# A change to a kernel

A Trainium2 kernel in raw Bass. Each change is traced through the code before it is run; then its result is given, and at the end why.

## The inputs

From the reference program:

~~~python
D_MODEL = 1024
BATCH = 1
SEQ = 512
DEPTH = 4
CHUNK = 64
N_META = 16
N_MIXERS = 3
N_POOL_LAYERS = (DEPTH + 2) // 3
N_DIFF_LAYERS = (DEPTH + 1) // 3
N_CONV_LAYERS = DEPTH // 3
POOL_WINDOWS = (2, 4, 8, 16)
POOL_GROUP = D_MODEL // len(POOL_WINDOWS)
DA_HEADS = 8
DA_HEAD_DIM = D_MODEL // (2 * DA_HEADS)
Q_BLOCK = 128
REL_BUCKETS = 32
REL_MAX_DIST = 128
CONV_WIDTH = 31
FFN_HIDDEN = ((8 * D_MODEL + 3 * 256 - 1) // (3 * 256)) * 256
RMS_EPS = 1e-6
LN_EPS = 1e-5
SUBLN_EPS = 1e-5
kernel_name = 'hybrid_pool_diffattn_conformer_trunk'
_drawn_inputs = setup_inputs
def setup_inputs(seed: int = 0) -> dict:
    key = jax.random.key(seed)
    ks = jax.random.split(key, 32)
    D, F = D_MODEL, FFN_HIDDEN
    return {
        'x': _normal(ks[0], (BATCH, SEQ, D), 1.0),
        'meta_tokens': _normal(ks[1], (N_META, D), 1.0),
        'norm_mix_g': 1.0 + _normal(ks[2], (DEPTH, D), 0.05),
        'norm_ffn_g': 1.0 + _normal(ks[3], (DEPTH, D), 0.05),
        'final_norm_g': 1.0 + _normal(ks[4], (D,), 0.05),
        'rel_bias_table': _normal(ks[5], (REL_BUCKETS, DA_HEADS), 0.5),
        'pool_w': _normal(ks[6], (N_POOL_LAYERS, len(POOL_WINDOWS), POOL_GROUP, POOL_GROUP), POOL_GROUP ** -0.5),
        'pool_b': _normal(ks[7], (N_POOL_LAYERS, D), 0.02),
        'pool_scale': 0.5 + _normal(ks[8], (N_POOL_LAYERS, D), 0.05),
        'attn_w_qkv': _normal(ks[9], (N_DIFF_LAYERS, D, 3 * D), D ** -0.5),
        'attn_w_o': _normal(ks[10], (N_DIFF_LAYERS, D, D), D ** -0.5),
        'attn_lambda_q1': _normal(ks[11], (N_DIFF_LAYERS, DA_HEAD_DIM), 0.1),
        'attn_lambda_k1': _normal(ks[12], (N_DIFF_LAYERS, DA_HEAD_DIM), 0.1),
        'attn_lambda_q2': _normal(ks[13], (N_DIFF_LAYERS, DA_HEAD_DIM), 0.1),
        'attn_lambda_k2': _normal(ks[14], (N_DIFF_LAYERS, DA_HEAD_DIM), 0.1),
        'attn_subln_g': 1.0 + _normal(ks[15], (N_DIFF_LAYERS, 2 * DA_HEAD_DIM), 0.05),
        'conv_w_in': _normal(ks[16], (N_CONV_LAYERS, D, 2 * D), D ** -0.5),
        'conv_b_in': _normal(ks[17], (N_CONV_LAYERS, 2 * D), 0.02),
        'conv_dw_w': _normal(ks[18], (N_CONV_LAYERS, CONV_WIDTH, D), CONV_WIDTH ** -0.5),
        'conv_dw_b': _normal(ks[19], (N_CONV_LAYERS, D), 0.02),
        'conv_ln_g': 1.0 + _normal(ks[20], (N_CONV_LAYERS, D), 0.05),
        'conv_ln_b': _normal(ks[21], (N_CONV_LAYERS, D), 0.02),
        'conv_w_out': _normal(ks[22], (N_CONV_LAYERS, D, D), D ** -0.5),
        'conv_b_out': _normal(ks[23], (N_CONV_LAYERS, D), 0.02),
        'ffn_w_gate': _normal(ks[24], (DEPTH, D, F), D ** -0.5),
        'ffn_w_up': _normal(ks[25], (DEPTH, D, F), D ** -0.5),
        'ffn_w_down': _normal(ks[26], (DEPTH, F, D), F ** -0.5),
    }
def setup_inputs(seed=0):
    import zlib
    import numpy as np
    out = dict(_drawn_inputs(seed))
    spreads = {}
    factors = {'conv_b_in': 6.062, 'conv_dw_b': 3.624, 'conv_ln_b': 6.416, 'conv_b_out': 4.35}
    for name, (base, spread) in spreads.items():
        noise = np.random.default_rng([zlib.crc32(name.encode()), seed]).standard_normal(out[name].shape)
        drawn = base * np.exp(spread * noise) if base else spread * noise
        out[name] = __import__('jax').numpy.asarray(drawn.astype(out[name].dtype))
    for name, factor in factors.items():
        out[name] = (out[name] * factor).astype(out[name].dtype)
    return out
~~~

## The kernel

This version passes the check below. Parts that the changes do not touch are left out, as marked.

~~~python
import itertools
import math
from contextlib import ExitStack
import numpy as np
import concourse.bass as bass
from concourse import mybir
F32 = mybir.dt.float32
F32R = mybir.dt.float32r
I32 = mybir.dt.int32
ALU = mybir.AluOpType
ACT = mybir.ActivationFunctionType
ds = bass.ds
P = 128
D = 1024
SEQ = 512
META = 16
TOK = META + SEQ
HALF = TOK // 2
# ... lines 19 to 21 left out
HEADS = 8
# ... lines 23 to 46 left out
QT = SEQ // P
RMS_EPS, LN_EPS, SUBLN_EPS = 1e-6, 1e-5, 1e-5
LAM_INIT = 0.8 - 0.6 * math.exp(-0.3 * 1)
SLOT = 1024
# ... lines 51 to 82 left out
ROWS = 50
# ... lines 84 to 108 left out
    cols, first = [], {}
    def phase(name, sizes):
        first[name] = len(cols)
# ... lines 112 to 139 left out
class Memory:
    def __init__(self, nc, ctx):
# ... lines 142 to 152 left out
        self.ident = new("ident", [P, P])
# ... lines 154 to 156 left out
        self.rstd = new("rstd", [P, TOK])
        self.sumsq = new("sumsq", [P, TOK])
        self.square = new("square", [P, TOK])
# ... lines 160 to 166 left out
        self.rms_eps = self.lam_s[:, 6:7]
# ... lines 168 to 207 left out
        self.bias = new("bias", [P, HEADS * TOK])
# ... lines 209 to 223 left out
        self.om_work = new("om_work", [P, P])
# ... lines 225 to 247 left out
        self.o_r = new("o_r", [P, 5])
# ... lines 249 to 253 left out
        self.o_diag_lo = self.w_lo[:, 2:4, EARLY * P:SLOT]
# ... lines 255 to 279 left out
        self.out_rows = new("out_rows", [P, QT, D])
        self.gain_rows = new("gain_rows", [P, D])
        self.out_squares = new("out_squares", [P, D])
class Semaphores:
    def __init__(self, sem):
# ... lines 285 to 301 left out
        self.lo_ready = sem("lo_ready")
        self.negated = sem("negated")
        self.cv_added = sem("cv_added")
        self.lo_added = [sem(f"lo_added{n}") for n in range(2)]
# ... lines 306 to 308 left out
        self.token_sums = sem("token_sums")
        self.diag_ready = sem("diag_ready")
        self.rstd_sums = sem("rstd_sums")
        self.rstd_ready = sem("rstd_ready")
        self.rooted = sem("rooted")
# ... lines 314 to 343 left out
        self.turned_hi = sem("turned_hi")
        self.turned_lo = sem("turned_lo")
        self.pv_done = sem("pv_done")
        self.o_copied = sem("o_copied")
        self.o_squares = sem("o_squares")
# ... lines 349 to 354 stand in the diff
        self.o_normed = sem("o_normed")
        self.o_hi_ready = sem("o_hi_ready")
        self.o_lo_ready = sem("o_lo_ready")
        self.qk_meta_copied = sem("qk_meta_copied")
        self.v_meta_copied = sem("v_meta_copied")
# ... lines 360 to 424 left out
def group_of(h):
    return GROUPS.get(h) if isinstance(h, int) else None
# ... lines 427 to 440 left out
def trunk(nc, a, out):
    cols, first = plan()
    tiles = len(cols)
    ctx = ExitStack()
    with ctx:
# ... lines 446 to 457 left out
        def halves(ap, half=HALF):
            return ap if half == SEQ else ap.rearrange("p (b n) -> p b n", b=2)
        def banks(b, half):
            return ps[:, b, 0:SEQ] if half == SEQ else ps[:, b:b + 2, 0:half]
# ... lines 462 to 484 left out
        def _(sp):
# ... lines 486 to 505 left out
            def free(off, i, per):
                if off >= SLOTS:
                    sp.wait_ge(s.lo_ready, off + i * per - SLOTS + 1)
# ... lines 509 to 529 left out
            def load_ffn(layer):
                wg, wu, wd = (a[name][layer] for name in ("ffn_w_gate", "ffn_w_up", "ffn_w_down"))
                part0, down0 = first[f"part{layer}"], first[f"down{layer}"]
                def load_product_pair(i, q):
                    f0 = HEAD_F + 2 * q
                    for slot, (w, f) in enumerate(((wg, f0 + 1), (wg, f0), (wu, f0 + 1), (wu, f0))):
                        if q in (0, 2 * MID_PARTS):
                            sp.wait_ge(s.lo_ready, i * 4 + (part0 + 2 * q + slot + 1))
# ... lines 538 to 603 left out
        def _(pool):
# ... lines 605 to 610 left out
            pool.affine_select(out=m.ident[:, :], in_=m.ident[:, :], compare_op=ALU.not_equal, fill=1.0, base=0,
# ... lines 612 to 633 left out
            diagonal = m.ident[:, :].rearrange("p (o c) -> p o c", o=1).to_broadcast([P, 4, P])
# ... lines 635 to 638 left out
            def sum_squares(r, hn):
                wait(pool, s.token_sums, r)
                wait(pool, s.rstd_ready, r)
# ... lines 642 to 647 left out
                with pool.Fori(0, NB) as d:
                    if r in SUMS_OF_SQUARES:
                        pool.wait_ge(s.square_ready, d + (squares_before(r) + 1))
                        square = blk({R_FFN1: m.o_square, R_FFN2: m.cv_square}.get(r, m.x_square), d)
                    else:
                        pool.wait_ge(s.h_ready, d + (NB * hn + 1))
                        pool.tensor_tensor(m.square[:, :], blk(m.h, d), blk(m.h, d), ALU.mult)
                        pool.drain()
                        square = m.square[:, :]
                    pool.tensor_tensor(m.sumsq[:, :], m.sumsq[:, :], square, ALU.add).then_inc(s.sumsq_ready, 1)
# ... lines 658 to 660 left out
            for i0, n, b in bucket_runs():
                last = pool.tensor_copy(m.rel[:, i0:i0 + n], m.table[:, b:b + 1].to_broadcast([HEADS, n]))
# ... lines 663 to 667 left out
            pool.dma_start(m.bias[:, :].rearrange("p (h n) -> p h n", h=HEADS),
# ... lines 669 to 672 left out
            pool.memset(m.om_work[:, :], 0.0)
# ... lines 674 to 676 left out
            for hd in range(HEADS):
                at = slice(hd * META, (hd + 1) * META)
                pool.dma_start(m.bias_meta[at, at],
                               bass.AP(rel_dram.tensor, hd * P * REL_PITCH - REL0, [[REL_PITCH - 1, META], [1, META]]))\
                    .then_inc(s.bias_in, 16)
            pool.wait_ge(s.bias_in, 16 * (1 + HEADS))
            for hd in range(HEADS):
                pool.memset(m.bias[0:CHUNK, hd * TOK + BIAS0 + CHUNK:(hd + 1) * TOK], MASKED)
            pool.drain()
            pool.tensor_copy(m.bias_cur[:, :], m.bias[:, 0:TOK]).then_inc(s.bias_cur_ready, 1)
            def row_factors(hd):
                x, r, t, v = m.o_x[:, :], m.o_r[:, :], m.o_t[:, :], m.o_v[:, :]
                pool.wait_ge(s.o_guessed, hd + 1)
                for step in range(2):
# ... lines 691 to 698 left out
                        pool.drain()
                        pool.tensor_scalar(t, t, 1.0, 1.875, ALU.mult, ALU.add)
                    else:
                        pool.tensor_scalar(t, t, -0.5, 1.5, ALU.mult, ALU.add)
# ... lines 703 to 710 stand in the diff
                    e.then_inc(s.o_diagonal, 1)
                    return
                pool.tensor_copy(m.o_r_hi[:, :], m.o_r[:, :])
# ... lines 714 to 719 stand in the diff
                row_factors(hd - 1)
            with pool.Fori(1, HEADS - 2) as hd:
                next_head(hd)
            for hd in (HEADS - 2, HEADS - 1):
                next_head(hd)
# ... lines 725 to 727 left out
                pool.wait_ge(s.cv_ready, c + 1)
                if c > 0:
                    pool.wait_ge(s.cv_added, 16 * c)
                pool.dma_start(m.cv_sum[:, :], blk(m.cv, c), accum_op=ALU.add).then_inc(s.cv_added, 16)
# ... lines 732 to 745 stand in the diff
                if c > 1:
                    add_channels(c - 2)
            add_channels(NB - 2)
            sum_squares(R_FFN2, H_CONV)
# ... lines 750 to 760 left out
        def _(pe):
# ... lines 762 to 779 left out
            def sum_squares(square):
                for j, d in enumerate(LN_SUMS):
# ... lines 782 to 785 left out
                    for n, t in enumerate((0, 128, 256, 384, TOK - P)):
                        at = j * 5 + n
                        mm = pe.matmul(ps[:, 7, at:at + P], blk(square, d, t, P), m.ones[:, :], start=True, stop=True)
# ... lines 789 to 795 left out
            def spread_rstd(r):
                pe.wait_ge(s.diag_ready, spreads(r) + 1)
                for hf in range(2):
                    mm = pe.matmul(ps[:, 6 + hf, 0:HALF], m.ones[:, :], m.square[:, hf * HALF:(hf + 1) * HALF],
                                   start=True, stop=True)
                mm.then_inc(s.rstd_sums, 1)
            def pool_layer(name, which, r, yn, hn):
                t0 = first[name]
                def rows_times_weights(i, groups=range(4)):
                    base = 2 * (i % 4)
                    rows = TILE_ROWS[i]
                    if i == 3 and r not in SUMS_OF_ROWS:
                        pe.wait_ge(s.rstd_ready, r + 1)
                    if i == 4:
                        pe.wait_ge(s.z_ready, TILES * which + 1)
                    for g in groups:
                        if i == 0:
                            pe.wait_ge(s.lo_ready, t0 + g + 1)
# ... lines 814 to 881 left out
            def pair_layer(name, n, e0, r, yn, hn, t0, half, conv=False, pooled=None):
                tile0 = first[name]
                def head_by_blocks():
# ... lines 885 to 899 left out
                    pe.wait_ge(s.lo_ready, tile0 + 2)
# ... lines 901 to 912 left out
                def pairs(i, head, pars=range(2)):
                    for par in pars:
# ... lines 915 to 921 left out
                        for c in range(2):
# ... lines 923 to 925 left out
                            if head and par == 1 and c == 1:
                                pe.wait_ge(s.rstd_ready, r + 1)
                            pe.wait_ge(s.lo_ready, i * 4 + (t + 1))
# ... lines 929 to 949 left out
            def out_layer(name, hn, x_hi, x_lo, split, per_round, ready, ready0, entry, t0=0, half=HALF):
                tile0 = first[name]
                per = per_round * len(split)
                def round_of(i, head):
                    for g in range(per_round):
# ... lines 955 to 960 left out
                        for c, n in enumerate(split):
                            t = tile0 + g * len(split) + c
                            pe.wait_ge(s.lo_ready, i * per + (t + 1))
# ... lines 964 to 973 left out
            def conv_out():
# ... lines 975 to 980 left out
                for g in range(4):
                    pe.wait_ge(s.lo_ready, tile0 + g + 1)
# ... lines 983 to 987 left out
                for g in range(NB):
                    if g >= 4:
                        pe.wait_ge(s.lo_ready, tile0 + g + 1)
# ... lines 991 to 993 left out
            def ffn(layer, r, yn, hn, t0=0, half=HALF, pooled=None):
# ... lines 995 to 1034 left out
                def part(i, j):
# ... lines 1036 to 1043 left out
                    for d in range(4):
                        if d % 2 == 0:
                            pe.wait_ge(s.lo_ready, i * 4 + (t + d // 2 + 1))
# ... lines 1047 to 1062 left out
                    for d in range(4, NB):
                        if d % 2 == 0:
                            pe.wait_ge(s.lo_ready, i * 4 + (t + d // 2 + 1))
                            pe.wait_ge(s.part_read, i * 4 + (parts0 + 4 * j + d // 2 - 1))
                        block_of(d, 0, 4)
                def down():
# ... lines 1069 to 1076 left out
                    for d in range(2):
                        pe.wait_ge((s.snaps, s.c11_ready)[d], 2 * done)
                        pe.wait_ge(s.lo_ready, down0 + d + 1)
# ... lines 1080 to 1084 left out
                    for d in range(2, NB):
                        pe.wait_ge(s.lo_ready, down0 + d + 1)
# ... lines 1087 to 1089 left out
                def down_rows():
# ... lines 1091 to 1093 left out
                    def rows_of(i, b, k0, k1):
# ... lines 1095 to 1101 left out
                        for k in range(k0, k1):
                            pe.wait_ge(s.lo_ready, down0 + k + 1)
# ... lines 1104 to 1138 left out
            def project(h, par, c, k0, k1):
                head = isinstance(h, int) and h == 0
                tile0 = first["attn"]
                if k0 == 0:
                    if head and c == 0:
# ... lines 1144 to 1146 left out
                    elif not head:
# ... lines 1148 to 1150 left out
                for k in range(k0, k1):
                    t = tile0 + (c if c < 2 else 2 + k // 4)
                    kk = k if c < 2 else k % 4
                    if kk == 0:
                        pe.wait_ge(s.lo_ready, h * 4 + (t + 1))
                    if head and c == 0:
# ... lines 1157 to 1184 left out
            def first_scores(h, par):
                score(h, par, 0)
                score(h, par, 1)
                if group_of(h):
                    score_meta(h)
            def turn_weights(h, tiles_j):
                for n, j in enumerate(tiles_j):
                    w = (m.weights0, m.weights1)[j % 2]
                    pe.wait_ge(s.weights_ready, tile_number(h, j) + 1)
                    for i in range(j + 1):
                        col = (i * len(tiles_j) + n) * P
                        pe.transpose(ps[:, 7, col:col + P], w[:, META + i * P:META + (i + 1) * P], m.ident[:, :])
                    mm = pe.transpose(ps[:, 6, n * P:(n + 1) * P], w[:, 0:P], m.ident[:, :])
                return mm
            def weights_times_v(h):
# ... lines 1200 to 1206 left out
                if group_of(h):
# ... lines 1208 to 1211 left out
            def o_sums(h):
# ... lines 1213 to 1216 left out
                if group_of(h):
                    mm = pe.matmul(ps[:, 6, QT:QT + 1], m.om_work[:, :], m.ones[:, 0:1], start=True, stop=True)
                mm.then_inc(s.turned, 1)
            def spread_factors(h):
# ... lines 1221 to 1224 left out
                            pe.wait_ge(s.o_diag_rest, 1)
                        mm = pe.matmul(ps[:, 7, j0 * P:j1 * P], m.ones[:, :], m.o_diag[:, j0 * P:j1 * P], start=True, stop=True)
                else:
                    for n, diagonal in enumerate((m.o_diag_hi, m.o_diag_lo)):
# ... lines 1229 to 1234 stand in the diff
                for i in range(QT):
                    pe.transpose(ps[:, 7, i * P:(i + 1) * P], m.v[:, META + i * P:META + (i + 1) * P], m.ident[:, :])
                mm = pe.transpose(ps[:, 6, 0:P], m.v[:, 0:P], m.ident[:, :])
                if group_of(h):
                    pe.wait_ge(s.v_meta_copied, h + 1)
                    mm = pe.transpose(ps[:, 6, P:2 * P], m.v_meta[:, :], m.ident[:, :])
# ... lines 1241 to 1243 left out
            def out_early(g, k):
                tile = first["attn_out"] + g
                if k == 0:
                    pe.wait_ge(s.lo_ready, tile + 1)
# ... lines 1248 to 1269 left out
            def out_late(g):
                tile = first["attn_out"] + NB + g // 2
                if g % 2 == 0:
                    pe.wait_ge(s.lo_ready, tile + 1)
# ... lines 1274 to 1288 left out
            def turn_last_weights(h):
                banks67_free(h + 2, "w3")
                mm = turn_weights(h, (3,))
                if group_of(h):
                    pe.wait_ge(s.weights_ready, tile_number(h, QT) + 1)
                    mm = pe.transpose(ps[:, 6, P:2 * P], m.weights_meta[:, :], m.ident[:, :])
                mm.then_inc(s.turned, 1)
            def attention_step(h, par, proj, mid, old):
                h1, h2 = h - 1, h - 2
# ... lines 1298 to 1301 left out
                if old:
                    turn_last_weights(h2)
# ... lines 1304 to 1311 left out
                if old:
                    pe.wait_ge(s.scores_read, tile_number(h1, QT if group_of(h1) else 1) + 1)
                    pe.wait_ge(s.turned_lo, turn_number(h, "w3") + 1)
                    weights_times_v(h2)
# ... lines 1316 to 1320 left out
                if old:
                    banks67_free(h, "sums")
                    o_sums(h2)
                if mid:
                    if old:
                        pe.wait_ge(s.o_copied, h2 + 1)
# ... lines 1327 to 1343 left out
            def attention_last_scores():
                h, h1, h2 = HEADS, HEADS - 1, HEADS - 2
# ... lines 1346 to 1359 left out
                pe.wait_ge(s.o_copied, h2 + 1)
# ... lines 1361 to 1373 left out
            def attention_end():
                h2 = HEADS - 1
                turn_last_weights(h2)
                some_early(3)
                pe.wait_ge(s.turned_lo, turn_number(HEADS + 1, "w3") + 1)
                weights_times_v(h2)
                some_early(3)
                banks67_free(HEADS + 1, "sums")
                o_sums(h2)
                some_early(5)
                banks67_free(HEADS + 1, "o")
                spread_factors(h2)
# ... lines 1386 to 1393 left out
            for i, n in enumerate(TILE_ROWS):
# ... lines 1395 to 1397 left out
                for d in range(NB):
                    mm = pe.transpose(ps[:, 2 * (i % 3) + d // 4, (d % 4) * P:(d % 4) * P + n],
                                      m.x_rows[0:n, i, d * P:(d + 1) * P], m.ident[0:n, 0:n])
# ... lines 1401 to 1403 left out
            for d in range(NB):
                mm = pe.transpose(ps[:, 7, d * ROWS:(d + 1) * ROWS], m.vec_rows[:, d * P:(d + 1) * P],
                                  m.ident[0:ROWS, 0:ROWS])
# ... lines 1407 to 1421 left out
            pair_layer("conv_in", NB, 2 * HEAD_F, R_CONV, Y_CONV, H_FFN1, 0, HALF, conv=True)
# ... lines 1423 to 1443 left out
        def ahead(name, n_groups, per_group, rounds):
            t0 = first[name]
            def tiles_of(last, g):
                shift = (rounds - 1) * (n_groups // rounds) * per_group if last else 0
# ... lines 1448 to 1452 left out
        def _(act):
# ... lines 1454 to 1460 left out
                act.activation(m.w_hi[:, slot, 0:n], m.w_raw[:, slot, 0:n], ACT.Copy).then_inc(s.hi_ready, 1)
            def y_hi(d, hn, yn, row, t0, n):
                act.wait_ge(s.h_ready, d + (NB * hn + 1))
                act.activation(blk(m.y_hi, d, t0, n), blk(m.h, d, t0, n), ACT.Copy, scale=vec_col(row, d))\
# ... lines 1465 to 1472 stand in the diff
                    act.activation(blk(square, d), blk(src, d), ACT.Square).then_inc(s.square_ready, 1)
            def negative_hi(t):
                act.activation(m.w_lo[:, t % SLOTS, :], m.w_raw[:, t % SLOTS, :], ACT.Copy, scale=-1.0)\
                   .then_inc(s.negated, 1)
# ... lines 1477 to 1492 stand in the diff
                one(n_rounds - 1, True)
            def pool_layer(name, which, r, y_in, hn, yn, row):
                tile0 = first[name]
                if name == "pool0":
# ... lines 1497 to 1506 left out
                def add_bias(d):
                    act.wait_ge(s.y_ready, NB * y_in + d + 1)
                    act.activation(blk(m.h, d), blk(m.h, d), ACT.Identity, bias=m.pool_bs[:, which, d:d + 1])\
# ... lines 1510 to 1514 left out
                for i in range(TILES):
# ... lines 1516 to 1520 left out
                    act.activation(m.z_hi[0:n, i, :].rearrange("p (b n) -> p b n", b=2), ps[0:n, base:base + 2, :],
                                   ACT.Copy, scale=m.tok_r[0:n, i:i + 1]).then_inc(s.z_hi_ready, 1)
# ... lines 1523 to 1648 left out
            def exponentials(h, j):
# ... lines 1650 to 1658 left out
                for c in range(2):
                    e = act.activation(scores[rows, c, 0:keys], scores[rows, c, 0:keys], ACT.Exp,
                                       bias=neg_max[rows, c:c + 1], accum_out=m.row_sum[rows, 5 * c + j:5 * c + j + 1])
                e.then_inc(s.exps_ready, 1)
            def weights_hi(h, what, j0, j1, group=None):
                act.wait_ge(s.turned, turn_number(h, what) + 1)
                n, last = j1 + 1 - j0, j1 + 1
# ... lines 1666 to 1715 left out
            def attention_step(h, proj, mid, old):
                h1, h2 = h - 1, h - 2
# ... lines 1718 to 1805 left out
            act.activation(m.lam_s[:, 2:4], m.lam_s[:, 0:2], ACT.Exp).then_inc(s.lam_exps, 1)
# ... lines 1807 to 1833 left out
            def clear_edges():
# ... lines 1835 to 1837 left out
                for t in (m.u_hi, m.u_lo):
                    act.activation(t[:, :, :, 0], m.ident[:, 0:4].rearrange("p (a b) -> p a b", a=2), ACT.Copy, scale=0.0)
                act.wait_ge(s.vec_lo_ready, 1)
            def conv_gate(c):
# ... lines 1842 to 1849 left out
                for tap in range(tensor_taps(c)):
                    for dst, w in ((m.tap_hi, m.vec_hi), (m.tap_lo, m.vec_lo)):
                        e = act.activation(dst[:, par, LAST_TAPS - tap, :], m.diag[:, :], ACT.Copy,
                                           scale=w[:, ds(c * ROWS + (ROW_DW + tap), 1)].bitcast(F32))
                e.then_inc(s.taps_ready, 1)
                act.wait_ge(s.pairs_read, c + (2 * HEAD_F + 1))
                act.activation(m.cv_sig[:, :], m.cv_gate[:, :], ACT.Sigmoid, bias=vec_col(ROW_CONV_IN + 1, c))\
# ... lines 1857 to 1866 left out
            act.wait_ge(s.tile_used, first["conv_in"])
            act.activation(m.vec_hi[:, :], m.vec[:, :], ACT.Copy).then_inc(s.vec_hi_ready, 1)
            rounds("conv_in", NB, 2, NB // 2, conv_gate, True, negate=True)
            act.wait_ge(s.conv_done, NB - 1)
            swap_odd(NB - 2, 0)
            for g in (2, 3):
                split_hi(first["conv_out"] + g, 0, 0, SLOT)
# ... lines 1874 to 1876 left out
            for c in range(NB):
                act.wait_ge(s.cv_scaled, c + 1)
                act.activation(blk(m.cv, c), blk(m.cv, c), ACT.Silu, scale=vec_col(ROW_LNG, c),
                               bias=vec_col(ROW_LNB, c)).then_inc(s.cv_silu_ready, 1)
# ... lines 1881 to 1885 left out
            rounds("conv_out", NB, 1, 2, conv_out, True, 2, {2: [(first["up2"] - 4 + c, SLOT) for c in range(2)], 3: []})
# ... lines 1887 to 1889 left out
            for i in range(QT):
# ... lines 1891 to 1896 left out
                act.activation(m.out_rows[:, i, 0:SEQ], m.out_rows[:, i, 0:SEQ], ACT.Copy, scale=m.tok_r[:, i:i + 1])\
                    .then_inc(s.first_ready, 1)
        @block.vector
        def _(dve):
            def split_lo(t, i, per, n):
                if n == 0:
                    return
                slot = t % SLOTS
                dve.wait_ge(s.hi_ready, i * per + (t + 1))
                dve.tensor_tensor(m.w_lo[:, slot, 0:n], m.w_raw[:, slot, 0:n],
                                  m.w_hi[:, slot, 0:n].bitcast(F32), ALU.subtract).then_inc(s.lo_ready, 1)
# ... lines 1908 to 1928 left out
                rsqrt_seed(x, r)
                rsqrt_steps(x, r, m.tok_t[:, 0:n])
            def add_squares(r, j, square):
                dve.wait_ge(s.square_ready, squares_before(r) + 2 * j + 2)
# ... lines 1933 to 1942 stand in the diff
                dve.drain()
                dve.scalar_tensor_tensor(out=g, in0=t, scalar=1.5, in1=g, op0=ALU.add, op1=ALU.mult).then_inc(s.rstd_ready, 1)
                dve.drain()
            def rstd_of(r, eps, n=5, spread=True, before_copy=None):
                dve.wait_ge(s.token_sums, r + 1)
                sums = m.tok_x[:, 0:n] if r in SUMS_OF_ROWS else ps[:, 7, 0:n]
                if r in SUMS_OF_PAIRS:
                    sums = m.tok_x[:, 0:n]
                    dve.tensor_reduce(out=sums, in_=ps[:, 7, 0:n * len(LN_SUMS)].rearrange("p (j n) -> p n j", n=n),
                                      axis=mybir.AxisListType.X, op=ALU.add)
                    dve.drain()
                e = dve.tensor_scalar(m.tok_x[:, 0:n], sums, 1.0 / D, eps, ALU.mult, ALU.add)
                if not spread:
                    e.then_inc(s.rstd_ready, 1)
# ... lines 1957 to 1960 left out
                for i in range(QT):
                    dve.tensor_scalar(m.square[:, i * P:(i + 1) * P], m.ident[:, :], m.tok_r[:, i:i + 1], None,
                                      ALU.mult)
                dve.tensor_scalar(m.square[:, QT * P:TOK], m.ident[:, P - META:P], m.tok_r[:, QT:QT + 1], None,
# ... lines 1965 to 1968 left out
                dve.tensor_copy(halves(m.rstd[:, :]), banks(6, HALF)).then_inc(s.rstd_ready, 1)
                dve.drain()
            def rounds(name, groups, per_group, n_rounds, epilogue, before=None, early=0, first_part=None, given=None,
                       split=True):
                tiles_of = ahead(name, groups, per_group, n_rounds)
                per_round = groups // n_rounds
                def one(i, last, head=False):
                    for g in range(per_round):
                        if first_part and early:
                            first_part(i * per_round + g)
                        for t, n in given[g] if last and given and g in given else tiles_of(last, g):
                            if split and not (last and g < early):
                                split_lo(t + (early if head else 0), i, per_round * per_group, n)
                        if first_part and not early:
                            first_part(i * per_round + g)
                        if head and g == 0 and before:
                            before()
                        epilogue(i * per_round + g)
                begin = 0
                if before or early:
                    one(0, False, True)
                    begin = 1
                if begin < n_rounds - 1:
                    with dve.Fori(begin, n_rounds - 1) as i:
                        one(i, False)
                one(n_rounds - 1, True)
            def pool_layer(name, which, r, yn, hn, row):
# ... lines 1996 to 2003 left out
                if name == "pool0":
                    for c in (0, 1):
                        split_lo(tile0 + c, 0, 0, cols[tile0 + c])
                    for d in range(NB):
                        y_lo(d, Y_POOL0, ROW_MIX + 0, 0, TOK)
                        if d in (1, 3):
                            split_lo(tile0 + (3 + d) // 2, 0, 0, cols[tile0 + (3 + d) // 2])
# ... lines 2011 to 2015 left out
                if name == "pool0":
                    dve.wait_ge(s.lam_in, 16 * 4)
                    for n in range(2):
                        dve.drain()
                        e = dve.tensor_tensor_reduce(out=m.lam_prod[:, :], in0=m.lam_rows[:, 2 * n, :],
                                                     in1=m.lam_rows[:, 2 * n + 1, :], scale=1.0, scalar=0.0, op0=ALU.mult,
# ... lines 2022 to 2031 left out
                split_lo(tile0 + 4, 0, 0, cols[tile0 + 4])
                add_windows(0)
                split_lo(tile0 + 5, 0, 0, cols[tile0 + 5])
# ... lines 2035 to 2040 left out
            def out_rounds(name, per_group, n_rounds, half, t0, bank_bias, yn, row, sets=(0, 4), early=0, given=None,
                           before_low=None):
                def add(d):
# ... lines 2044 to 2047 left out
                    hd = halves(blk(m.h, d, t0, SEQ if half == SEQ else 2 * half), half)
# ... lines 2049 to 2061 left out
            def ffn(layer, r, yn, row, t0=0, half=HALF):
# ... lines 2063 to 2182 left out
                def tile_lo(i, j, c):
                    dve.wait_ge(s.hi_ready, i * 4 + (part0 + 4 * j + c + 1))
                    dve.tensor_tensor(m.w_lo[:, c, :], m.w_raw[:, c, :], m.w_hi[:, c, :].bitcast(F32), ALU.subtract)\
                       .then_inc(s.lo_ready, 1)
                def add_part(i, j, c):
                    dve.wait_ge(s.tile_used, i * 4 + (part0 + 4 * j + c + 1))
                    hd = m.h[:, 2 * c * TOK:(2 * c + 2) * TOK].rearrange("p (d t) -> p d t", d=2)[:, :, t0:t0 + n]
                    if half == SEQ:
                        src = ps[:, 4 * (c % 2):4 * (c % 2) + 2, 0:SEQ]
                    else:
                        hd = hd.rearrange("p d (b n) -> p d b n", b=2)
                        src = ps[:, 4 * (c % 2):4 * (c % 2) + 4, 0:half].rearrange("p (d b) n -> p d b n", d=2)
                    dve.tensor_tensor(hd, src, hd, ALU.add).then_inc(s.part_read, 1)
# ... lines 2196 to 2229 left out
                if layer == 3:
                    for c in range(SLOTS, LAST_F):
                        at = slice((c - SLOTS) * SLOT, (c - SLOTS + 1) * SLOT)
                        dve.wait_ge(s.hi_ready, down0 + c + 1)
                        dve.tensor_tensor(m.y_lo[:, at], m.w_raw[:, (down0 + c) % SLOTS, :], m.y_hi[:, at].bitcast(F32),
                                          ALU.subtract).then_inc(s.lo_ready, 1)
# ... lines 2236 to 2243 left out
            def row_maxima(h, par, j):
# ... lines 2245 to 2247 left out
                dve.wait_ge(s.scores_done, tile_number(h, j if j > 1 else QT if group_of(h) else 1) + 1)
# ... lines 2249 to 2298 left out
            def weights_lo(h, what, j0, j1, group=None):
                dve.wait_ge(s.turned_hi, split_number(h, what) + 1)
                n, last = j1 + 1 - j0, j1 + 1
# ... lines 2302 to 2312 left out
                dve.tensor_tensor(m.wtm[STRIP:STRIP + META, j0:last, :],
                                  ps[0:META, 6, 0:(last - j0) * P].rearrange("p (j e) -> p j e", e=P),
                                  m.wtm[0:META, j0:last, :].bitcast(F32), ALU.subtract).then_inc(s.turned_lo, 1)
            def guess_factors(h, step):
                dve.wait_ge(s.turned, turn_number(step, "sums") + 1)
                n = QT + bool(group_of(h))
# ... lines 2319 to 2322 left out
                rsqrt_seed(m.o_x[:, :], m.o_r[:, :]).then_inc(s.o_guessed, 1)
                if not (isinstance(h, int) and h == HEADS - 1):
                    return
                rsqrt_steps(m.o_x[:, :], m.o_r[:, :], m.o_t[:, :])
                dve.drain().then_inc(s.o_rooted, 1)
                for j in range(DVE_TILES):
                    e = dve.tensor_scalar(m.o_diag[:, j * P:(j + 1) * P], m.ident[:, :], m.o_r[:, j:j + 1], None, ALU.mult)
                e.then_inc(s.o_diagonal, 1)
            def norm_rows(h, step):
                dve.wait_ge(s.turned, turn_number(step, "o") + 1)
                if group_of(h):
# ... lines 2334 to 2343 left out
            def om_lo(h):
                a, b = GROUPS[h]
                hi, lo = (t[:, :].rearrange("p (h t) -> p h t", h=HEADS)[:, a:b, 0:META] for t in (m.o_hi, m.o_lo))
                dve.wait_ge(s.om_hi_ready, sum(g <= h for g in GROUPS))
                dve.tensor_tensor(lo, m.om_raw[:, group_cols(h)].rearrange("p (h t) -> p h t", t=META), hi.bitcast(F32),
                                  ALU.subtract).then_inc(s.om_ready, 1)
            def add_early(g):
                dve.wait_ge(s.tile_used, first["attn_out"] + g + 1)
                hd = halves(blk(m.h, g))
                dve.tensor_tensor(hd, banks(EARLY_BANKS[g], HALF), hd, ALU.add).then_inc(s.part_added, 1)
            def add_late(g):
# ... lines 2355 to 2358 left out
                hd = halves(blk(m.h, g))
                dve.tensor_tensor(hd, banks(LATE_BANKS[g], HALF), hd, ALU.add).then_inc(s.h_ready, 1)
            def read_projection(h, par, c, x, scale):
                dve.wait_ge(s.tile_used, h * 4 + (first["attn"] + (1, 2, 4)[c]))
                dve.scalar_tensor_tensor(out=halves(x[:, :]), in0=banks(proj_banks(par, c), HALF), scalar=scale,
                                         in1=halves(m.rstd[:, :]), op0=ALU.mult, op1=ALU.mult)\
                   .then_inc(s.qkv_read, 1)
            def v_lo(h, h1):
# ... lines 2367 to 2369 left out
                if group_of(h1):
# ... lines 2371 to 2373 left out
            def attention_step(h, par, mid, old):
                h1, h2 = h - 1, h - 2
                t0 = first["attn"]
                if mid:
                    split_lo(t0 + 1, h, 4, SLOT)
                    row_maxima(h1, par, 0)
                    row_maxima(h1, par, 1)
                    if group_of(h1):
                        meta_maxima(h1)
                if old:
                    weights_lo(h, "w3", 3, 3, h2 if group_of(h2) else None)
                if not (isinstance(h, int) and h <= 2):
                    o_lo(h - 3)
                split_lo(t0 + 2, h, 4, 512)
                if mid:
                    combine(h1, 0)
                    combine(h1, 1)
                    if group_of(h1):
# ... lines 2392 to 2398 left out
                split_lo(t0 + 3, h, 4, 512)
                if old:
                    guess_factors(h2, h)
                if mid:
                    row_maxima(h1, par, 2)
                split_lo(t0 + 4, h, 4, SLOT)
                read_projection(h, par, 1, m.k, 1.0)
                if mid:
                    dve.wait_ge(s.turned, turn_number(h, "w01") + 1)
                    combine(h1, 2)
                    weights_lo(h, "w01", 0, 1)
# ... lines 2410 to 2419 stand in the diff
                    dve.wait_ge(s.qk_hi_ready, h * 2 + (c + 1))
                    dve.tensor_tensor(m.qk_lo[:, c, :], x[:, :], m.qk_hi[:, c, :].bitcast(F32), ALU.subtract)\
                       .then_inc(s.qk_ready, 1)
                read_projection(h, par, 2, m.v, 1.0)
            def attention_last_scores():
                h, h1, h2 = HEADS, HEADS - 1, HEADS - 2
                out0 = first["attn_out"]
                o_lo(h - 3)
                split_lo(out0 + 1, 0, 0, EARLY * P)
# ... lines 2429 to 2434 left out
                split_lo(out0 + 2, 0, 0, EARLY * P)
# ... lines 2436 to 2439 left out
                guess_factors(h2, h)
                row_maxima(h1, 0, 2)
                split_lo(out0 + 3, 0, 0, EARLY * P)
# ... lines 2443 to 2447 left out
                norm_rows(h2, h)
                split_lo(out0 + 4, 0, 0, EARLY * P)
# ... lines 2450 to 2452 left out
                split_lo(out0 + 5, 0, 0, EARLY * P)
            def attention_end():
                h, h2 = HEADS + 1, HEADS - 1
                out0 = first["attn_out"]
                o_lo(h - 3)
                weights_lo(h, "w3", 3, 3, h2)
                for c in (6, 7):
                    split_lo(out0 + c, 0, 0, EARLY * P)
                add_early(4)
                guess_factors(h2, h)
                add_early(5)
                split_lo(out0 + NB, 0, 0, 512)
                norm_rows(h2, h)
                om_lo(h2)
                o_lo(h2)
                add_early(6)
                split_lo(out0 + NB + 1, 0, 0, 512)
                add_early(7)
                for c in range(2, LATE_TILES):
                    split_lo(out0 + NB + c, 0, 0, 512)
# ... lines 2473 to 2504 left out
            for d in range(NB):
# ... lines 2506 to 2508 left out
                if d in (3, 5):
                    split_lo(first["up1"] + d // 5, 0, 0, SLOT)
# ... lines 2511 to 2515 left out
            dve.tensor_tensor(m.diag[:, :], m.ident[:, 0:GROUP], m.ident[:, GROUP:P], ALU.add)
# ... lines 2517 to 2527 left out
            def conv_block(c):
# ... lines 2529 to 2531 left out
                r2 = halves(m.rstd[:, :])
                dve.wait_ge(s.tile_used, c * 2 + (first["conv_in"] + 2))
                dve.tensor_tensor(halves(m.cv_gate[:, :]), banks(base + 2, HALF), r2, ALU.mult)\
                   .then_inc(s.pairs_read, 1)
                dve.tensor_tensor(halves(m.cv_a[:, :]), banks(base, HALF), r2, ALU.mult)
# ... lines 2537 to 2556 left out
                                          m.u_hi[:, par, :, 1:PLANE].bitcast(F32),
                                          ALU.subtract).then_inc(s.u_lo_ready, 1)
                    if n == 5 and not (isinstance(c, int) and c == 0):
                        add_products(c - 1, 1 - par)
                dve.drain()
# ... lines 2562 to 2567 stand in the diff
            add_products(NB - 1, 1)
            dve.wait_ge(s.lo_ready, first["conv_out"] + 2)
            split_lo(first["conv_out"] + 2, 0, 0, SLOT)
            dve.wait_ge(s.cv_sums, 1)
            dve.tensor_scalar(halves(m.cv_mean[:, :]), banks(4, HALF), 1.0 / D, None, ALU.mult)
# ... lines 2573 to 2578 left out
            rstd_of(R_LN, LN_EPS, before_copy=lambda: split_lo(first["conv_out"] + 3, 0, 0, SLOT))
# ... lines 2580 to 2583 left out
            for c in range(NB):
                dve.tensor_tensor(blk(m.cv, c), blk(m.cv, c), m.rstd[:, :], ALU.mult).then_inc(s.cv_scaled, 1)
# ... lines 2586 to 2589 left out
            out_rounds("conv_out", 1, 2, HALF, 0, ROW_CONV_OUT, Y_FFN2, ROW_FFN + 2, (0, 2, 4, 6), 2,
                       {2: [(first["up2"] - 4 + c, SLOT) for c in range(2)], 3: []})
# ... lines 2592 to 2595 left out
            for i in range(QT):
# ... lines 2597 to 2600 left out
                dve.tensor_scalar(x, m.row_parts[:, 2 * i:2 * i + 1], 1.0 / D, RMS_EPS, ALU.mult, ALU.add)
                dve.drain()
                dve.wait_ge(s.row_summed, 2 * i + 2)
                dve.scalar_tensor_tensor(out=x, in0=m.row_parts[:, 2 * i + 1:2 * i + 2], scalar=1.0 / D, in1=x,
# ... lines 2605 to 2613 left out
def kernel(**inputs):
# ... lines 2615 to 2621 left out
    out = nc.dram_tensor("out_rows_dram", (1, SEQ, D), F32, kind="ExternalOutput").ap()
# ... lines 2623 to 2625 left out
~~~

## The check

Each version is built for the chip and then run in the instruction-level simulator with its race detector on. The run must end, and the outputs must be finite and agree with the reference within bounds. A version can fail by a data race, a semaphore race, a deadlock, NaN or inf, wrong values, a read of memory that it has not written, or a refusal by the build. The simulator fills memory that was never written with NaN and refuses most reads of bytes that still belong to an earlier tile.

## Change 1, to the kernel above

~~~diff
--- before.py
+++ after.py
@@ -349,6 +349,7 @@
         self.o_guessed = sem("o_guessed")
         self.o_diagonal = sem("o_diagonal")
         self.o_rooted = sem("o_rooted")
+        self.om_diagonal = sem("om_diagonal")
         self.o_diag_rest = sem("o_diag_rest")
         self.o_r_split = sem("o_r_split")
         self.ones_rounded = sem("ones_rounded")
@@ -703,8 +704,6 @@
                     pool.drain()
                     pool.tensor_tensor(r, t, r, ALU.mult)
                     pool.drain()
-                if group_of(hd):
-                    pool.tensor_scalar(m.om_work[:, :], m.ident[:, :], m.o_r[:, QT:QT + 1], None, ALU.mult)
                 if isinstance(hd, int) and hd == HEADS - 2:
                     for j in range(QT):
                         e = pool.tensor_scalar(m.o_diag[:, j * P:(j + 1) * P], m.ident[:, :], m.o_r[:, j:j + 1], None, ALU.mult)
@@ -714,6 +713,9 @@
                 pool.drain()
                 pool.tensor_tensor(m.o_r_lo[:, :], m.o_r[:, :], m.o_r_hi[:, :].bitcast(F32), ALU.subtract)\
                     .then_inc(s.o_r_split, 1)
+                if group_of(hd):
+                    pool.tensor_scalar(m.om_work[:, :], m.ident[:, :], m.o_r[:, QT:QT + 1], None, ALU.mult)\
+                        .then_inc(s.om_diagonal, 1)
             def next_head(hd):
                 pool.wait_ge(s.scores_read, tile_number(hd - 1, QT - 1) + 1)
                 pool.tensor_copy(m.bias_cur[:, :], m.bias[:, ds(hd * TOK, TOK)]).then_inc(s.bias_cur_ready, 1)
@@ -732,14 +734,15 @@
             def add_raw(c):
                 for n in range(2):
                     slot = (first["conv_in"] + 2 + n) % SLOTS if c % 2 == 0 else (first["conv_in"] + n) % SLOTS
-                    pool.wait_ge(s.negated, 2 * c + n + 1)
+                    pool.wait_ge(s.negated, 2 * c + n - 1)
                     pool.dma_start(m.w_lo[:, slot, :], m.w_raw[:, slot, :], accum_op=ALU.add).then_inc(s.lo_added[n], 16)
                 for n in range(2):
-                    pool.wait_ge(s.lo_added[n], 16 * (c + 1))
+                    pool.wait_ge(s.lo_added[n], 16 * c)
                     pool.drain().then_inc(s.lo_ready, 1)
-            pool.wait_ge(s.lo_ready, first["conv_in"] + 2)
+            pool.wait_ge(s.lo_ready, first["conv_in"] + 4)
             for c in range(NB):
-                add_raw(c)
+                if c > 0:
+                    add_raw(c)
                 if c == 0:
                     pool.memset(m.cv_sum[:, :], 0.0)
                     pool.drain()
@@ -1229,6 +1232,8 @@
                         mm = pe.matmul(ps[:, 7, 0:QT * P], m.ones_r[:, :], diagonal, start=n == 0, stop=n == 1)
                 if group_of(h):
                     cols = group_cols(h)
+                    if h < HEADS - 1:
+                        pe.wait_ge(s.om_diagonal, 1)
                     mm = pe.matmul(ps[:, 6, 0:cols.stop - cols.start], m.ones[:, :], m.om_work[:, cols], start=True, stop=True)
                 mm.then_inc(s.turned, 1)
             def turn_v(h):
@@ -1465,8 +1470,9 @@
                    .then_inc(s.y_hi_ready, 1)
             def root(r):
                 act.wait_ge(s.token_sums, r + 1)
-                act.activation(halves(m.square[:, :]), banks(6, HALF), ACT.Sqrt, scale=1.0 / D, bias=m.rms_eps)\
-                   .then_inc(s.rooted, 1)
+                log = halves(m.square[:, :])
+                act.activation(log, banks(6, HALF), ACT.Ln, scale=1.0 / D, bias=m.rms_eps)
+                act.activation(halves(m.rstd[:, :]), log, ACT.Exp, scale=-0.5).then_inc(s.rooted, 1)
             def squares(ready, ready0, src, square):
                 for d in range(NB):
                     act.wait_ge(ready, ready0 + d + 1)
@@ -1477,16 +1483,16 @@
             def rounds(name, groups, per_group, n_rounds, epilogue, peel=False, early=0, given=None, negate=False):
                 tiles_of = ahead(name, groups, per_group, n_rounds)
                 per_round = groups // n_rounds
-                def one(i, last, ahead=0):
+                def one(i, last, ahead=0, head=False):
                     for g in range(per_round):
                         for t, n in given[g] if last and given and g in given else tiles_of(last, g):
                             if not (last and g < early):
                                 split_hi(t + ahead, i, per_round * per_group, n)
-                                if negate:
+                                if negate and not (head and g == 0):
                                     negative_hi(t)
                         epilogue(i * per_round + g)
                 if peel:
-                    one(0, False, early)
+                    one(0, False, early, True)
                 if int(peel) < n_rounds - 1:
                     with act.Fori(int(peel), n_rounds - 1) as i:
                         one(i, False)
@@ -1933,10 +1939,8 @@
                 a, b = blk(square, 2 * j), blk(square, 2 * j + 1)
                 dve.tensor_tensor(a, a, b, ALU.add).then_inc(s.square_pairs, 1)
             def rstd_of_root(r):
-                ms, g, t = (halves(x[:, :]) for x in (m.square, m.rstd, m.square))
+                g, t = (halves(x[:, :]) for x in (m.rstd, m.square))
                 dve.wait_ge(s.rooted, roots(r) + 1)
-                dve.reciprocal(g, ms)
-                dve.drain()
                 dve.scalar_tensor_tensor(out=t, in0=banks(6, HALF), scalar=D * RMS_EPS, in1=g, op0=ALU.add, op1=ALU.mult)
                 dve.drain()
                 dve.scalar_tensor_tensor(out=t, in0=t, scalar=-0.5 / D, in1=g, op0=ALU.mult, op1=ALU.mult)
@@ -2410,10 +2414,10 @@
                     row_maxima(h1, par, 3)
                 if old:
                     norm_rows(h2, h)
+                if old and group_of(h2):
+                    om_lo(h2)
                 if mid:
                     combine(h1, 3)
-                if old and group_of(h2):
-                    om_lo(h2)
                 if mid:
                     weights_lo(h, "w2", 2, 2)
                 for c, x in enumerate((m.q, m.k)):
@@ -2562,6 +2566,8 @@
                 dve.tensor_tensor(sums[0], sums[0], sums[1], ALU.add)
             def conv_start():
                 dve.memset(m.cv_u[:, 0:UPAD], 0.0)
+                for c in (2, 3):
+                    split_lo(first["conv_in"] + c, 0, 0, SLOT)
                 rstd_of_root(R_CONV)
             rounds("conv_in", NB, 2, NB // 2, conv_block, conv_start, split=False)
             dve.drain()
~~~

### Trace

1. The hunks, in order.
- Semaphores: adds `om_diagonal`.
- `row_factors` on Pool: the write of `m.om_work` from `m.ident` and `m.o_r[:, QT:QT + 1]` moves from before the `HEADS - 2` branch to after `o_r_split`, and now increments `om_diagonal`.
- `add_raw` and its loop: waits on `negated` and `lo_added` drop by one pair, c = 0 is skipped, and the first `lo_ready` wait rises from +2 to +4.
- PE `spread_factors`: a wait on `om_diagonal` for `h < HEADS - 1`; touches `ps` bank 6.
- ACT `root`: `Sqrt` into `m.square` becomes `Ln` into `m.square`, then `Exp` into `m.rstd`, then `rooted`.
- ACT `rounds`: a `head` flag skips `negative_hi` for g = 0 of the peeled round.
- DVE `rstd_of_root`: the reciprocal and its drain go; `m.rstd` now arrives from ACT.
- DVE `attention_step`: `om_lo(h2)` moves ahead of `combine(h1, 3)`.
- DVE `conv_start`: `split_lo` of conv_in tiles 2 and 3 is added.

2. Can the `om_work` increment be skipped by the early return? The printed calls are `row_factors(hd - 1)` inside `next_head`, with a register head in the `Fori` and integers for `next_head(6)` and `next_head(7)`. `group_of` returns `None` for a register, so only heads 5 and 6 can take the new branch. Head 6 is `HEADS - 2` and returns before it. `GROUPS` is left out. DVE's `attention_step` calls `om_lo` for group heads through `h2`, at most 5, and `attention_end` calls `om_lo(7)` without a condition. `attention_last_scores`, where `h2` is 6, prints no `om_lo` in its shown lines. This fits groups at 5 and 7. Head 5 reaches the increment, giving 1, which is the value PE waits for. Nothing printed contradicts that.

3. Is `m.o_r` overwritten while Pool still reads column `QT`? The next writer is `guess_factors(6, 8)`, which waits for `turned` of step 8. PE increments the step-7 "o" count of `turned` only after `pe.wait_ge(s.om_diagonal, 1)`. So Pool's read has completed by then, and PE's read of `m.om_work` is ordered by the same wait. For head 7 the wait is omitted; its `om_work` writer stands in unseen lines that the diff does not alter.

4. Counts of `add_raw`. ACT's call has 8 groups, 2 tiles each, 4 rounds, hence 2 groups per round. The peeled round has g = 0 without negation and g = 1 with it: `negated` reaches 2 after g = 1. For c = 1 the waits are 2·1+0−1 = 1 and 2. For c = 4 they are 7 and 8. For c = 7 they are 13 and 14, and the increments total 16 − 2 = 14. `lo_added[n]` receives its first 16 at c = 1, where the wait is 16; at c = 4 it is 64, and at c = 7 it is 112 after seven DMAs. Each one asks for the full count of every DMA so far, so no partial completion can meet it.

5. Who supplies the low parts of tiles 2 and 3 now? `split_lo(first["conv_in"] + c, 0, 0, SLOT)` waits `hi_ready` for t + 1, reads `w_raw` and `w_hi`, writes `w_lo` and increments `lo_ready` by 1. DVE therefore brings `lo_ready` to first + 4. Pool waits for exactly that before its own drains add 5 and 6, so the two incrementing engines are not concurrent. The tile list in `ahead` is partly left out, but `add_raw`'s slot formula for c = 0, `first + 2 + n`, names the same two tiles.

6. Could the earlier DVE wait close a cycle? DVE waits for `hi_ready` at first + 4 before it waits for `rooted`. ACT issues `split_hi` for both tiles before `conv_gate(0)`. PE needs `lo_ready` at first + 3 for par 1, c 0, and waits on `rstd_ready` only at par 1, c 1. DVE now gives tile 2 before `rstd_of_root`, so PE gets there. The exact place of `root(R_CONV)` on ACT is not printed. If it precedes the round, the old version already needed `token_sums` before tile 2 was negated, so no dependency on the new splits arises. No cycle is visible.

7. Does moving `om_lo` deadlock? It waits on `om_hi_ready`, produced by ACT after `norm_rows`. `combine(h1, 3)` now follows. A cycle would need ACT's high split to stand behind something that waits for head h1's fourth weight tile. Those weights are turned as "w3" in the next step. ACT's step is left out, so this is not certain, but no printed line forms the cycle.

8. Arithmetic of the new root. With S the sum in banks 6 and 7, ACT gives g = exp(−0.5·ln(S/D + eps)), an approximate reciprocal root. DVE forms (S + D·eps)·g, then times −0.5/D times g, then adds 1.5 and multiplies by g: one Newton step. The constants match. The operands are legal: ACT may read PSUM, and `m.rms_eps` is a `[P, 1]` bias already used by the old instruction.

9. Is the chain inside `root` ordered? The two lines are
`act.activation(log, banks(6, HALF), ACT.Ln, scale=1.0 / D, bias=m.rms_eps)`
`act.activation(halves(m.rstd[:, :]), log, ACT.Exp, scale=-0.5).then_inc(s.rooted, 1)`.
`log` is `halves(m.square[:, :])`, 528 fp32 per partition. The first instruction writes those bytes and carries no increment; the second reads all of them. Between them stand no `drain` and no wait. The ACT queue is strict FIFO, but that gives issue order. The Trainium skill's VectorE page warns that a same-engine read-after-write needs a semaphore, and it reports a stale read on ScalarE too, for an accumulator output used by the next op's scale.

10. Does any other line order it? `act.wait_ge(s.token_sums, r + 1)` comes before the `Ln`, and `rooted` fires after the `Exp`. Neither lies between them. Other printed chains guard this: `add_bias` rewrites `m.h` on ACT, and `y_hi` waits on `h_ready` before reading it; DVE drains between each pair of dependent steps in `rstd_of_root`, and Pool does so in `row_factors`. The removed `dve.reciprocal` had both a cross-engine wait before it and a drain after it. The replacement moves that dependence onto ACT without either. The read of `m.square` is unordered against its write on every call of `root`.

11. What of ACT's new write of `m.rstd` against older DVE readers? Those reads belong to the preceding layer, whose `h` updates feed the squares and then `token_sums`. The data chain appears to order them, though several links are left out. DVE's later writes to `m.square` follow `rooted`, after the `Exp` has finished reading.

12. Weighing. The semaphore counts, tile splits and `om_work` hand-over trace cleanly where printed. The `om_lo` move rests on unseen ACT lines and is only a possible fault. The `Ln` to `Exp` dependence through `m.square` has no ordering on any schedule, and `root` runs before the conv phase is finished, so the race detector should meet it first. The forecast is a data race on `m.square`.

Verdict before the run: it fails with a data race (chance of passing: 8 in 100).

### Result

The version failed with a data race.

~~~text
RaceCondition: Single-core race (core 0)
READ(square_61) without proper synchronization with prior op WRITE(square_61) which is Activation instruction #56, but this READ is only synchronized with Activation instructions through #50.
Prior Instruction I-13611 : ACT Activation wait:S[token_sums]>=2 out=[dt.float32@square_61_set:[[528, 128], [1, 528]]] in=[dt.float32@ps_set+3072:[[4096, 128], [512, 2], [1, 264]], dt.float32@lam_s_66_set+6:[[8, 128], [1, 1]], 0.0009765625, 0] func=ActivationFunctionType.Ln 
Current Instruction I-13612 : ACT Activation out=[dt.float32@rstd_59_set:[[528, 128], [1, 528]]] in=[dt.float32@square_61_set:[[528, 128], [1, 528]], 0, -0.5, 0] func=ActivationFunctionType.Exp  update:S[rooted]++1
~~~

## Trying a fix

Step 9 found it. Instruction I-13611, the `ACT.Ln` waiting for `token_sums>=2`, writes `square_61`; I-13612, the `ACT.Exp` into `rstd_59`, reads it, synchronized only through Activation #50, not #56. Completion of the write must precede the read; a drain supplies that on every call.

~~~diff
--- before.py
+++ after.py
@@ -1473,4 +1473,5 @@
                 log = halves(m.square[:, :])
                 act.activation(log, banks(6, HALF), ACT.Ln, scale=1.0 / D, bias=m.rms_eps)
+                act.drain()
                 act.activation(halves(m.rstd[:, :]), log, ACT.Exp, scale=-0.5).then_inc(s.rooted, 1)
             def squares(ready, ready0, src, square):
~~~

The drain makes ACT finish the `Ln` before the `Exp` reads `m.square`, for every `root` call, and changes no semaphore count. No other engine has to act, so it adds no cycle. What remains is what the first fault may hide: ACT's write of `m.rstd` against older DVE reads, and the moved `om_lo`, both resting on left-out lines. The other counts trace cleanly, so a pass is likely. Chance of passing: 85 in 100.

The patched version passed the check.

The pass confirms that one `act.drain()` orders the pair. The patched version was not run on a chip. The patch cures the fault and keeps the whole change. The forecast's doubts over `m.rstd` and the moved `om_lo`, which rested on left-out lines, did not show as faults in the check, though no hunk was tested alone.

## Why change 1 failed

The rule comes from the message: issue order on ACT does not count as synchronization. The Trainium skill (PSUM page) says that a drain waits until the engine is fully idle. Before the change, `root` had one `Sqrt`, whose result DVE read after its wait on `rooted`.

Harm on a chip is unclear. The skill's VectorE page measured stale same-engine reads for a DVE tile's tail and for a ScalarE accumulator output used as `scale`. Neither case is a whole tile reread by ACT in the same order, as here.

The trace in hindsight. The forecast of the trace was right. Step 9 decided it by quoting both activations and finding nothing between them; step 10 ruled out `token_sums` and `rooted`. The recount agrees: 528 columns, `negated` waits of 1 and 2 at c = 1 and 13 and 14 at c = 7, and 14 increments.

Step 2 inferred the contents of `GROUPS`. Steps 5, 6, 7 and 11 leaned on left-out lines, and step 10 took `add_bias`'s increment from one. The patched version keeps the `om_lo` move, the tile splits, the `om_diagonal` hand-over and ACT's write of `m.rstd`, so the doubts of steps 2, 6, 7 and 11 are settled for the check.

To carry over. When one instruction is split into two on the same engine, TensorE apart, chained through a buffer, look between them for a drain or for a wait from which the first one's completion follows; a wait before the first and an increment after the second do not order the pair.
